# A change to a kernel

A Trainium2 kernel in Tile. Each change is traced through the code before it is run; then its result is given, and at the end why.

## The inputs

From the reference program:

~~~python
D_MODEL = 1024
BATCH = 1
SEQ = 2048
DEPTH = 2
DEC_BATCH = 8
DEC_SEQ = 16
PAST_LEN = 128
CHUNK = 64
D_PLE = 256
A_HEADS = 8
A_KV_HEADS = 2
A_HEAD_DIM = 64
A_GROUP = A_HEADS // A_KV_HEADS
A_WIDTH = A_HEADS * A_HEAD_DIM
A_KV_WIDTH = A_KV_HEADS * A_HEAD_DIM
WINDOW = 128
WINDOW_CHUNKS = WINDOW // CHUNK
ROT_DIM = A_HEAD_DIM // 4
ROPE_THETA = 500000.0
B_HEADS = 4
B_KEY_DIM = 64
B_VAL_DIM = 128
B_QK_WIDTH = B_HEADS * B_KEY_DIM
B_WIDTH = B_HEADS * B_VAL_DIM
GATE_RANK = 16
GATE_TAU = 16.0
GLA_BLOCK = 16
D_MIX = A_WIDTH + B_WIDTH
IN_SPLITS = (A_WIDTH, A_KV_WIDTH, A_KV_WIDTH, A_WIDTH, B_QK_WIDTH, B_QK_WIDTH, B_WIDTH, B_WIDTH, GATE_RANK)
IN_COLS = sum(IN_SPLITS)
NEG_INF = -1e30
kernel_name = "hymba_swa_sink_gla_streaming_step"
_drawn_inputs = setup_inputs
def setup_inputs(seed: int = 0) -> dict:
    key = jax.random.key(seed)
    ks = jax.random.split(key, 20)
    f32 = jnp.float32
    nrm = lambda k, shape, s: jax.random.normal(k, shape, f32) * s
    swa_rows = min(WINDOW, PAST_LEN)
    return {
        "x_prompt": nrm(ks[0], (BATCH, SEQ, D_MODEL), 1.0),
        "x_sample": nrm(ks[1], (DEC_BATCH, DEC_SEQ, D_MODEL), 1.0),
        "cache_k": nrm(ks[2], (DEPTH, DEC_BATCH, swa_rows, A_KV_HEADS, A_HEAD_DIM), 1.0),
        "cache_v": nrm(ks[3], (DEPTH, DEC_BATCH, swa_rows, A_KV_HEADS, A_HEAD_DIM), 1.0),
        "state_gla": nrm(ks[4], (DEPTH, DEC_BATCH, B_HEADS, B_KEY_DIM, B_VAL_DIM), 0.5),
        "p_prompt": nrm(ks[5], (DEPTH, BATCH, SEQ, D_PLE), 1.0),
        "p_sample": nrm(ks[6], (DEPTH, DEC_BATCH, DEC_SEQ, D_PLE), 1.0),
        "norm_g": 1.0 + nrm(ks[7], (DEPTH, D_MODEL), 0.02),
        "w_in": nrm(ks[8], (DEPTH, D_MODEL, IN_COLS), D_MODEL ** -0.5),
        "q_norm_g": 1.0 + nrm(ks[9], (DEPTH, A_HEAD_DIM), 0.02),
        "k_norm_g": 1.0 + nrm(ks[10], (DEPTH, A_HEAD_DIM), 0.02),
        "sinks": nrm(ks[11], (DEPTH, A_HEADS), 0.5),
        "w_gate_up": nrm(ks[12], (DEPTH, GATE_RANK, B_QK_WIDTH), GATE_RANK ** -0.5),
        "b_gate": nrm(ks[13], (DEPTH, B_QK_WIDTH), 0.1),
        "gla_norm_g": 1.0 + nrm(ks[14], (DEPTH, B_VAL_DIM), 0.02),
        "w_out": nrm(ks[15], (DEPTH, D_MIX, D_MODEL), D_MIX ** -0.5),
        "pe_norm_g": 1.0 + nrm(ks[16], (DEPTH, D_MODEL), 0.02),
        "w_pe": nrm(ks[17], (DEPTH, D_PLE, D_MODEL), D_PLE ** -0.5),
        "w_pg": nrm(ks[18], (DEPTH, D_MODEL, D_MODEL), D_MODEL ** -0.5),
    }
def setup_inputs(seed=0):
    import zlib
    import numpy as np
    out = dict(_drawn_inputs(seed))
    spreads = {}
    factors = {'q_norm_g': 33.356, 'sinks': 200.0, 'gla_norm_g': 5.758, 'pe_norm_g': 48.473}
    for name, (base, spread) in spreads.items():
        noise = np.random.default_rng([zlib.crc32(name.encode()), seed]).standard_normal(out[name].shape)
        drawn = base * np.exp(spread * noise) if base else spread * noise
        out[name] = __import__('jax').numpy.asarray(drawn.astype(out[name].dtype))
    for name, factor in factors.items():
        out[name] = (out[name] * factor).astype(out[name].dtype)
    return out
~~~

## The kernel

This version passes the check below. Parts that the changes do not touch are left out, as marked.

~~~python
from collections import deque
from contextlib import ExitStack
import concourse.bass as bass
import concourse.tile as tile
from concourse import mybir
from concourse._compat import with_exitstack
F32 = mybir.dt.float32
F32R = mybir.dt.float32r
U8 = mybir.dt.uint8
ACTF = mybir.ActivationFunctionType
ALU = mybir.AluOpType
AX = mybir.AxisListType
DEPTH = 2
TT = 128
NT = 17
NP = 16
KD = 8
GROUPS = [[0, 1, 2], [3, 4, 5, 6], [7, 8, 9, 10], [11, 12, 13], [14, 15, 16]]
GC = (0, 3)
Z = dict(eg=0, gk=2, yp=1, ym=6, pga=1, pqk=1, pvb=2, pgb=3, pG=3, pgb0=0, lanes=2, keepk=1, keepq=-1, tga=2, wo=-1,
         y1=1, y2=1, y3=1, ya=1, yb=1, raw=4, hx=4, vbe=2, po0=6, wah=0, th=3)
GMAX = 512
# ... lines 23 to 33 left out
C_ID, C_COS, C_SIN, C_OH = 0, 128, 128 + NT * 16, 128 + 2 * NT * 16
C_TOT = C_OH + 8
# ... lines 36 to 38 left out
def hybrid_step(ctx: ExitStack, tc: tile.TileContext, a: dict, o: dict):
    nc = tc.nc
    V, A, G, PE, SP = nc.vector, nc.scalar, nc.gpsimd, nc.tensor, nc.sync
    const = ctx.enter_context(tc.tile_pool(name="const", bufs=1))
    xt_p = ctx.enter_context(tc.tile_pool(name="xt", bufs=1))
# ... lines 44 to 52 stand in the diff
    ab3 = [const.tile([128, 96], F32, name=f"ab{i}") for i in range(3)]
    mk = const.tile([128, 2, 128], U8, name="mk")
    ones_r = const.tile([128, 128], F32R, name="ones_r")
    epst = const.tile([128, 1], F32, name="epst")
    onet = const.tile([128, 1], F32, name="onet")
    mhalf = const.tile([128, 8], F32, name="mhalf")
    at_sb = [const.tile([128, 4, 128], F32, name=f"at{i}") for i in range(2)]
    kc = const.tile([128, 128], F32, name="kc")
    vc = const.tile([128, 128], F32, name="vc")
    ident = cst[:, C_ID:C_ID + 128]
    vb_p = ctx.enter_context(tc.tile_pool(name="vbp", bufs=1))
    hbuf = dram.tile([128, KD, NT * TT], F32, name="hbuf")
    def cos_of(t):
        return cst[:, C_COS + 16 * t:C_COS + 16 * t + 16]
    def sin_of(t):
        return cst[:, C_SIN + 16 * t:C_SIN + 16 * t + 16]
    def ptt(out, in0, in1, op1, eng=None):
        (eng or G).tensor_tensor(out=out, in0=in0, in1=in1, op=op1)
    def pm(n=512):
        return ps_m.tile([128, n], F32, tag="mm", name="mm")
# ... lines 73 to 84 stand in the diff
    for l in range(DEPTH):
        for gi in range(len(GROUPS)):
            for nm, wd in IN_BLOCKS:
                off = IN_OFF[nm][0]
                plan.append((l, gi, nm, 8, wd, a["w_in"][l, :, off:off + 8 * wd].rearrange("p (k c) -> p k c", k=8)))
            for b in range(4):
                plan.append((l, gi, f"o{b}", 8, 256, a["w_out"][l, :, b]))
# ... lines 92 to 95 left out
    for bi, (_, _, nm, K, wd, src) in enumerate(plan):
        for k0 in range(0, K, 2):
# ... lines 98 to 108 left out
    def w_dma(upto):
        while st["dma"] < min(upto, len(pieces)):
            bi, k0, src, wd = pieces[st["dma"]]
# ... lines 112 to 115 left out
    def w_split(n=1):
        for _ in range(n):
# ... lines 118 to 120 left out
            bi, k0, _, wd = pieces[i]
# ... lines 122 to 150 left out
        for _ in range(n):
# ... lines 152 to 173 left out
        A.activation(out=ah[:, 0, :n], in_=acc[:, :n], func=ACTF.Copy)
# ... lines 175 to 177 left out
        ps = pt([128, n])
        PE.matmul(out=ps, lhsT=ones_r, rhs=ah[:, 0, :n], start=True, stop=False)
# ... lines 180 to 182 left out
        A.activation(out=y[:, :n], in_=ps, func=ACTF.Ln, bias=epst)
        A.activation(out=y[:, :n], in_=y[:, :n], func=ACTF.Exp, scale=-0.5)
        V.tensor_tensor(out=r[:, :n], in0=y[:, :n], in1=y[:, :n], op=ALU.mult)
        V.scalar_tensor_tensor(out=r[:, :n], in0=ps, scalar=EPS, in1=r[:, :n], op0=ALU.add, op1=ALU.mult)
        V.tensor_scalar(out=r[:, :n], in0=r[:, :n], scalar1=-0.5, scalar2=1.5, op0=ALU.mult, op1=ALU.add)
        V.tensor_tensor(out=r[:, :n], in0=r[:, :n], in1=y[:, :n], op=ALU.mult)
# ... lines 189 to 191 left out
        V.tensor_tensor(out=pd[:, :nt], in0=ps.rearrange("p (t i) -> p t i", i=TT),
                        in1=ident.unsqueeze(1).to_broadcast([128, nt, TT]), op=ALU.mult)
        c = const.tile([128, 6, 4], F32, tag="cols", name="cols", bufs=2)
        V.tensor_reduce(out=c[:, 5, :nt], in_=pd[:, :nt], axis=AX.X, op=ALU.add)
        G.tensor_scalar(out=c[:, 5, :nt], in0=c[:, 5, :nt], scalar1=EPS, scalar2=None, op0=ALU.add)
        G.tensor_tensor(out=c[:, 0, :nt], in0=c[:, 5, :nt], in1=mhalf[:, :nt], op=ALU.pow)
        G.tensor_scalar(out=c[:, 1, :nt], in0=c[:, 0, :nt], scalar1=0.5, scalar2=None, op0=ALU.mult)
        G.tensor_scalar(out=c[:, 2, :nt], in0=c[:, 5, :nt], scalar1=EPS, scalar2=None, op0=ALU.mult)
        G.tensor_scalar(out=c[:, 3, :nt], in0=c[:, 5, :nt], scalar1=4.0 / 128, scalar2=None, op0=ALU.mult)
        G.tensor_scalar(out=c[:, 4, :nt], in0=c[:, 5, :nt], scalar1=4 * EPS, scalar2=None, op0=ALU.mult)
# ... lines 202 to 204 left out
    def acc_square(pool, acc, src, n, first, eng=None):
# ... lines 206 to 214 left out
    def prep_x(pool, l, gi, slot, out, whole=False):
# ... lines 216 to 219 left out
        if whole:
            full = pool.tile([128, KD, n], F32, tag="hfull", name="hfull", bufs=1)
# ... lines 222 to 225 left out
        def load(k):
            if whole:
                return full[:, k, :]
            t = pool.tile([128, GMAX], F32, tag="hx", name="hx", bufs=Z["hx"])
            SP.dma_start(out=t[:, :n], in_=src[:, k, t0:t0 + n])
            return t
# ... lines 232 to 272 left out
    def unit_b(xt, w, ti, c0, cn, ps_=None):
        ps = (ps_ or pm)(cn)
# ... lines 275 to 278 left out
    def unit_a(xt, w, m, s0, sn, ps_=None, gate=None):
        ps = (ps_ or pm)(sn)
        c = slice(m * 128, m * 128 + 128)
        mm3(ps, gate=gate, sides=[(w[:, 0, k, c], w[:, 1, k, c], xt[k // 4][:, k % 4, 0, s0:s0 + sn], xt[k // 4][:, k % 4, 1, s0:s0 + sn])
                 for k in range(KD)])
        return ps
    def phase_in(l, gi, ip, xn, mslot, S_in):
        tiles = GROUPS[gi]
# ... lines 287 to 289 left out
        kT = ip.tile([128, nt + 1, 128], F32, tag="kT", name="kT", bufs=1)
        vT = ip.tile([128, nt + 1, 128], F32, tag="vT", name="vT", bufs=1)
# ... lines 292 to 294 left out
        abT = ip.tile([96, GMAX], F32R, tag="ga_t", name="abT", bufs=Z["th"])
        qs = xt_p.tile([128, 2, 4, 512], F32, tag=f"{mslot}1", name="qs")
        qT = qs[:, 0]
# ... lines 298 to 303 left out
        def is_sample(t):
            return t == NP
        def qk_norm(ps, nh, g, ti, y=None):
            t = tiles[ti]
            w = nh * 64
            sq = ip.tile([128, 256], F32, tag="qsq", name="qsq", bufs=1)
# ... lines 310 to 342 left out
        for ti, t in enumerate(tiles):
# ... lines 344 to 368 left out
            rstd_rows(xn[3], ip.tile([128, GMAX], F32, tag="ga_t", name="nyx", bufs=Z["th"]), rb, n)
        for b in range(2):
            w = w_get(l, gi, f"q{b}")
            yq = ip.tile([128, 4, 4, 64], F32, tag="E", name="yq", bufs=2)
            for ti, t in enumerate(tiles):
# ... lines 374 to 377 left out
                def fin(ti=ti, t=t, y=y, b=b):
# ... lines 379 to 381 left out
                    C = 8 if is_sample(t) else 2
                    A.activation(out=qT[:, ti].rearrange("p (c j i) -> p j c i", c=C, j=4)[:, 2 * b:2 * b + 2],
                                 in_=p.rearrange("p j (c i) -> p j c i", c=C), func=ACTF.Copy)
                late.append(fin)
                tick(nt + Z["keepq"])
                if b == GC[0] and ti == min(GC[1], nt - 1):
                    late.append(lambda: gate_chain(l, ip, nt, n, subs, abT, bs, tiles))
        while len(late) > nt + Z["keepq"]:
            late.popleft()()
# ... lines 391 to 419 stand in the diff
            for e in range(4):
                wd = P.shape[2] if wd_of is None else wd_of[e % 2]
                p0 = 0 if wd_of is None else 128 - 64 * (e % 2)
                V.tensor_scalar(out=P[:, e, p0:p0 + wd], in0=P[:, e, p0:p0 + wd], scalar1=den[:, 0, e:e + 1], scalar2=0.5,
                                op0=ALU.mult, op1=ALU.mult)
        def gate_mix(ot, ti, C):
            tmp = ip.tile([128, 4, 128], F32, tag="ga_t", name="ga_t", bufs=Z["th"])
# ... lines 427 to 436 stand in the diff
            t = tiles[ti]
            first = t == 0
            ptf = ip.tile([128, 2, 2, 256], F32, tag="ptf", name="ptf", bufs=2)
            pth = ip.tile([128, 2, 256], F32, tag="pth", name="pth", bufs=2)
# ... lines 441 to 447 stand in the diff
                    if first:
# ... lines 449 to 458 stand in the diff
                ph = pt([128, 2, 128])
                for g in range(2):
                    Pc = P[:, 2 * g:2 * g + 2, :].rearrange("p c k -> p (c k)")
                    if not first:
                        PE.transpose(out=pf[:, 0, g, :], in_=Pc[:, 0:128], identity=ident)
                    PE.transpose(out=pf[:, 1, g, :], in_=Pc[:, 256:384], identity=ident)
                    m = 64 if first else 128
                    PE.transpose(out=ph[0:m, g, :], in_=Pc[:, 128:128 + m], identity=ident)
                h = slice(hp * 128, hp * 128 + 128)
                if first:
                    A.activation(out=ptf[:, 1, :, h], in_=pf[:, 1], func=ACTF.Copy)
                else:
                    A.activation(out=ptf[:, :, :, h].rearrange("p c g r -> p (c g) r"), in_=pf.rearrange("p c g r -> p (c g) r"), func=ACTF.Copy)
                hs = slice(0, 64) if first else slice(0, 128)
                V.tensor_copy(pth[hs, :, h], ph[hs])
                for _ in range(Z["yb"]):
# ... lines 475 to 498 stand in the diff
            ckT = ip.tile([128, 8, 128], F32, tag="E", name="ckT", bufs=2)
            cv = ip.tile([128, 8, 128], F32, tag="E", name="cv", bufs=2)
            vo = [ip.tile([16, 4, 128], F32, tag="sgb", name=f"vo{i}", bufs=2) for i in range(2)]
            SP.dma_start(out=ckT, in_=a["ckT"][l])
            SP.dma_start(out=cv, in_=a["cv"][l])
            for b in range(8):
                SP.dma_start(out=vo[b // 4][:, b % 4, :], in_=vT[b * 16:b * 16 + 16, ti + 1, :])
            yield
            pts = []
            ptfs = ip.tile([128, 2, 512], F32, tag="ptf", name="ptf", bufs=2)
            ptfs = [ptfs[:, 0], ptfs[:, 1]]
# ... lines 510 to 529 stand in the diff
                for e in range(4):
                    PE.transpose(out=pf[:, e, :], in_=P[:, e, 0:128], identity=ident)
                    PE.transpose(out=po[0:16, e, :], in_=P[:, e, 128:144], identity=ident)
                ptf = ptfs[g]
                pto = ip.tile([16, 512], F32, tag="on", name="pto", bufs=2)
                A.activation(out=ptf, in_=pf.rearrange("p e r -> p (e r)"), func=ACTF.Copy)
                V.tensor_copy(pto, po[0:16].rearrange("p e r -> p (e r)"))
                pts.append((ptf, pto))
# ... lines 538 to 552 stand in the diff
        if is_sample(tiles[-1]):
            aorder = aorder[-1:] + aorder[:-1]
        for ti, t in aorder:
            bg.append(attn_sample(ti) if is_sample(t) else attn_prompt(ti))
        def silu2(out, ps, n_, half):
            th = ip.tile([128, 512], F32, tag="ga_t", name="th", bufs=Z["th"])
            A.activation(out=th[:, :n_], in_=ps, func=ACTF.Tanh, scale=half)
            V.scalar_tensor_tensor(out=out, in0=th[:, :n_], scalar=1.0, in1=ps, op0=ALU.add, op1=ALU.mult)
# ... lines 561 to 574 left out
        for b, nm in enumerate(("qb", "kb")):
            w = w_get(l, gi, nm)
            for m in range(2):
                for si, (s0, sn) in enumerate(subs):
# ... lines 579 to 581 left out
                    pv = ps.rearrange("p (t i) -> p t i", i=TT)
                    rv = rb[:, s0:s0 + sn].rearrange("p (t i) -> p t i", i=TT)
                    if b == 0:
                        ev = V.scalar_tensor_tensor(out=dst, in0=pv, scalar=0.125, in1=rv, op0=ALU.mult, op1=ALU.mult)
                        if m <= Z["eg"]:
                            done["egate"] = ev.ins
                    else:
                        V.tensor_tensor(out=dst, in0=pv, in1=rv, op=ALU.mult)
                    pump(Z["pqk"])
        def gla_exps(ti):
            b = bs[:, ti]
            qv, kv = qkb[:, 0, ti], qkb[:, 1, ti]
# ... lines 594 to 599 stand in the diff
            def v4(x, q):
                return x.rearrange("p h (q i) -> p (h q) i", q=q)
            if sample:
                b4 = v4(b, 8)
                V.tensor_tensor(out=v4(E[:, 2], 8), in0=b4[:, :, 15:16].to_broadcast([128, 16, 16]), in1=b4, op=ALU.subtract)
                A.activation(out=E[:, 0], in_=b, func=ACTF.Exp, scale=1.0 / 16)
                A.activation(out=E[:, 1], in_=b, func=ACTF.Exp, scale=-1.0 / 16)
                A.activation(out=E[:, 2], in_=E[:, 2], func=ACTF.Exp, scale=1.0 / 16)
                dec = ip.tile([128, 2, 8], F32, tag="dec8", name="dec8", bufs=1)
                G.tensor_copy(dec.rearrange("p h b -> p (h b)"), v4(E[:, 0], 8)[:, :, 15])
# ... lines 610 to 616 stand in the diff
            r2 = b2[:, :, 31:32].to_broadcast([128, 4, 32])
            a2 = v4(ar[:, 1], 2)
            V.tensor_tensor(out=a2[:, :, 0:32], in0=r2, in1=b2[:, :, 0:32], op=ALU.subtract)
            V.tensor_tensor(out=a2[:, :, 32:64], in0=b2[:, :, 32:64], in1=r2, op=ALU.subtract)
            r1 = b[:, :, 63:64].to_broadcast([128, 2, 64])
            V.tensor_tensor(out=ar[:, 2, :, 0:64], in0=r1, in1=b[:, :, 0:64], op=ALU.subtract)
            V.tensor_tensor(out=ar[:, 2, :, 64:128], in0=b[:, :, 64:128], in1=r1, op=ALU.subtract)
# ... lines 624 to 628 left out
            dec = ip.tile([128, 2, 1], F32, tag="dec", name="dec", bufs=2)
# ... lines 630 to 636 left out
            ptt(E[:, 3, :, 64:128], E[:, 3, :, 64:128], qv[:, :, 64:128], ALU.mult)
            V.tensor_tensor(out=E[:, 4], in0=E[:, 4], in1=kv, op=ALU.mult)
            ptt(E[:, 5], E[:, 5], qv, ALU.mult)
# ... lines 640 to 659 stand in the diff
                G.memset(at, 0.0)
                m = mk[:, 1]
            else:
# ... lines 663 to 670 stand in the diff
            ke = ip.tile([128, 256], F32, tag="ke", name="ke", bufs=3 if is_sample(tiles[-1]) else 2)
            A.activation(out=ke, in_=pk, func=ACTF.Copy)
            return at, ke
        def gla_norm_gate(po, sgb, ti):
# ... lines 675 to 687 stand in the diff
            if mixes[1] is None:
                assert done["attn"] == nt
                mixes[1] = xt_p.tile([128, 4, 2, GMAX], F32R, tag=f"{mslot}1", name="mix1")
            s = slice(ti * TT, ti * TT + TT)
            p = pt([128, 4, 128])
            for h in range(4):
                PE.transpose(out=p[:, h, :], in_=on[:, h, :], identity=ident)
            gg = vec[:, l, V_GG:V_GG + 1]
            A.activation(out=mixes[1][:, :, 0, s], in_=p, func=ACTF.Copy, scale=gg)
            V.scalar_tensor_tensor(out=mixes[1][:, :, 1, s], in0=p, scalar=gg, in1=mixes[1][:, :, 0, s],
                                   op0=ALU.mult, op1=ALU.subtract)
        def gla_prompt(ti, sgb):
# ... lines 700 to 712 stand in the diff
                PE.matmul(out=pu[hs, hp, :], lhsT=ke[:, h * 64:h * 64 + 64], rhs=vt[:, h * 128:h * 128 + 128],
                          start=True, stop=True)
            S2 = const.tile([128, 2, 128], F32, tag="S", name="S", bufs=2)
            for hp in range(2):
                V.scalar_tensor_tensor(out=S2[:, hp, :], in0=S[:, hp, :], scalar=dec[:, hp], in1=pu[:, hp, :],
                                       op0=ALU.mult, op1=ALU.add)
            done["S"] = S2
            if tiles[ti] == NP - 1:
                SP.dma_start(out=o["sp"][l], in_=S2)
            for _ in range(Z["y2"]):
                yield
            on = gla_norm_gate(po, sgb[ti], ti)
            for _ in range(Z["y3"]):
# ... lines 726 to 775 stand in the diff
        def gla(ti, sgb):
            with tc.issue_after(done["egate"]):
                E, dec = gla_exps(ti)
            for _ in range(Z["y1"]):
                yield
# ... lines 781 to 787 stand in the diff
            for ti in order:
                with tc.issue_after(done["egate"]):
                    E, dec = gla_exps(ti)
                for _ in range(Z["y1"]):
                    yield
                at, ke = gla_scores(ti, E)
                done["g2"][ti] = (E, dec, at, ke)
                yield
        def gla_post(ti, sgb):
# ... lines 797 to 803 stand in the diff
        for b in range(2):
            w = w_get(l, gi, f"vb{b}")
            for ti in range(nt):
# ... lines 807 to 821 left out
        for ti in order:
# ... lines 823 to 825 left out
        for ti in order:
            sgb = ip.tile([128, 512], F32, tag="sgb", name="sgb", bufs=2)
            for b, w in enumerate((w0, w1)):
                ps = unit_b(xt, w, ti, 0, 256)
                silu2(sgb[:, b * 256:b * 256 + 256], ps, 256, cols[:, 1, ti:ti + 1])
                if b == 1:
                    sgbs[ti] = sgb
                pump(Z["pgb"])
        drain()
        return mixes, done["S"]
# ... lines 836 to 842 stand in the diff
                mz = ip.tile([128, 512], F32, tag="ga_t", name="zm", bufs=Z["th"])
                A.activation(out=e[:, :sn], in_=ps, func=ACTF.Abs, bias=bgt)
                V.tensor_scalar(out=mz[:, :sn], in0=ps, scalar1=bgt, scalar2=0.0, op0=ALU.add, op1=ALU.min)
                A.activation(out=e[:, :sn], in_=e[:, :sn], func=ACTF.Exp, scale=-1.0)
                A.activation(out=e[:, :sn], in_=e[:, :sn], func=ACTF.Ln, bias=onet)
                for ti in range(s0 // TT, (s0 + sn) // TT):
                    step = 16 if tiles[ti] == NP else TT
                    for u in range(ti * TT, ti * TT + TT, step):
# ... lines 851 to 856 stand in the diff
        subs = subs_of(n)
        src = a["h"] if l == 0 else hbuf
        dst = o["y"] if l == DEPTH - 1 else hbuf
# ... lines 860 to 863 left out
        SP.dma_start(out=pr[:, :, :n], in_=a["p"][l, :, :, t0:t0 + n])
        def load(m):
            t = gp.tile([128, GMAX], F32, tag="hl", name="hl", bufs=3)
            SP.dma_start(out=t[:, :n], in_=src[:, m, t0:t0 + n])
            return t
        q = [load(0), load(1)]
        A.activation(out=phl[:, 0, :, :n], in_=pr[:, :, :n], func=ACTF.Copy, scale=0.5)
        V.scalar_tensor_tensor(out=phl[:, 1, :, :n], in0=pr[:, :, :n], scalar=0.5, in1=phl[:, 0, :, :n],
                               op0=ALU.mult, op1=ALU.subtract)
# ... lines 873 to 904 left out
        def evac(mt, pe, ps):
            th = gp.tile([128, 512], F32, tag="gth", name="gth", bufs=2)
            ot = gp.tile([128, GMAX], F32, tag="ot", name="ot", bufs=2)
# ... lines 908 to 948 left out
    with tc.tile_pool(name="p0", bufs=1, reuse_waits="tile") as pp:
        SP.dma_start(out=vec, in_=a["vec"])
# ... lines 951 to 956 left out
        SP.dma_start(out=cst, in_=a["cst"])
        wg = pp.tile([96, DEPTH, 256], F32, name="wg")
        G.memset(wg, 0.0)
        for p0 in (0, 32, 64):
            SP.dma_start(out=wg[p0:p0 + 16], in_=a["wgu"])
        for i, _ in enumerate(px):
# ... lines 963 to 965 left out
        SP.dma_start(out=mkf, in_=a["mk"])
        V.tensor_copy(mk, mkf)
        A.activation(out=wgu, in_=wg, func=ACTF.Copy)
# ... lines 969 to 974 stand in the diff
            S = const.tile([128, 2, 128], F32, tag="S", name="S", bufs=2)
            G.memset(S, 0.0)
        with tc.tile_pool(name=f"ip{i}", bufs=1, reuse_waits="tile") as ip:
            mixes, S = phase_in(l, gi, ip, xt, ms, S)
        nxt = None
        if i + 1 < len(seq):
# ... lines 981 to 986 stand in the diff
    g = {k: np.asarray(v) for k, v in inputs.items()}
    c = np.ascontiguousarray
    def fm(x):
        return c(x.reshape(x.shape[0], -1, 128).transpose(2, 1, 0))
    h = fm(np.concatenate([g["x_prompt"].reshape(2048, 1024), g["x_sample"].reshape(128, 1024)], 0))
    p = c(np.stack([fm(np.concatenate([g["p_prompt"][l].reshape(2048, 256), g["p_sample"][l].reshape(128, 256)], 0))
# ... lines 993 to 997 left out
    def pair(nm, j):
        return rng(nm, 64 * j, 64) + rng(nm, 64 * (4 + j), 64)
# ... lines 1000 to 1009 left out
    for nm, wd in IN_BLOCKS:
# ... lines 1011 to 1036 left out
    cst = np.zeros((128, C_TOT), f)
    cst[:, C_ID:C_ID + 128] = np.eye(128, dtype=f)
    half = 8
# ... lines 1040 to 1055 left out
    cv = g["cache_v"].transpose(0, 2, 1, 3, 4).reshape(DEPTH, 128, 8, 128)
    s0 = g["state_gla"].reshape(DEPTH, 8, 2, 128, 128).transpose(0, 1, 3, 2, 4)
    return dict(h=h, p=p, w_in=w_in, w_out=w_out, w_pg=w_pg, w_pe=w_pe, wgu=wgu, vec=vec, cst=cst, mk=mk,
                ckT=c(ck), cv=c(cv), s0=c(s0))
_OUTS = dict(y=(128, 8, 2176), kp=(DEPTH, 128, 128), vp=(DEPTH, 128, 128), sp=(DEPTH, 128, 2, 128),
             ks=(DEPTH, 128, 128), vs=(DEPTH, 128, 128), ss=(DEPTH, 8, 128, 2, 128))
def kernel(**inputs):
# ... lines 1063 to 1068 left out
    arrays, ins, outs = {}, {}, {}
    for name, x in _prepare(inputs).items():
        arrays[f"in_{name}_dram"] = x
        ins[name] = nc.dram_tensor(f"in_{name}_dram", x.shape, _mybir.dt.from_np(x.dtype), kind="ExternalInput").ap()
    for name, shape in _OUTS.items():
        outs[name] = nc.dram_tensor(f"out_{name}_dram", shape, _mybir.dt.float32, kind="ExternalOutput").ap()
# ... lines 1075 to 1090 left out
~~~

## The check

Each version is built for the chip and then run in the instruction-level simulator with its race detector on. The run must end, and the outputs must be finite and agree with the reference within bounds. A version can fail by a data race, a semaphore race, a deadlock, NaN or inf, wrong values, a read of memory that it has not written, or a refusal by the build. The simulator fills memory that was never written with NaN and refuses most reads of bytes that still belong to an earlier tile. Tile gives a tile its slot at its first write; tiles of one tag take their slots in the order in which the code first writes them, while other ready work may be reordered; a deadlock over slots is found when the kernel is built.

## Change 1, to the kernel above

~~~diff
--- before.py
+++ after.py
@@ -44,9 +44,18 @@
     w_p = ctx.enter_context(tc.tile_pool(name="w", bufs=2))
     dram = ctx.enter_context(tc.tile_pool(name="dram", bufs=1, space=bass.MemoryType.DRAM))
     ps_m = ctx.enter_context(tc.tile_pool(name="ps_m", bufs=2, space=bass.MemoryType.PSUM))
-    ps_s = ctx.enter_context(tc.tile_pool(name="ps_s", bufs=2, space=bass.MemoryType.PSUM))
     ps_t = ctx.enter_context(tc.tile_pool(name="ps_t", bufs=2, space=bass.MemoryType.PSUM))
-    ps_o = ctx.enter_context(tc.tile_pool(name="ps_o", bufs=2, space=bass.MemoryType.PSUM))
+    banks = dict(pool=None, stack=None, n=0)
+    def banks_as(kind):
+        if banks["stack"] is not None:
+            banks["stack"].close()
+            banks["stack"] = None
+        if kind is None:
+            return
+        banks["n"] += 1
+        banks["stack"] = ExitStack()
+        banks["pool"] = banks["stack"].enter_context(
+            tc.tile_pool(name=f"ps_{kind}{banks['n']}", bufs=1, space=bass.MemoryType.PSUM, reuse_waits="tile"))
     cst = const.tile([128, C_TOT], F32, name="cst")
     vec = const.tile([128, DEPTH, V_TOT], F32, name="vec")
     wgu = const.tile([96, DEPTH, 256], F32R, name="wgu")
@@ -73,12 +82,14 @@
     rot = [0]
     def pw(n=512):
         rot[0] += 1
-        p, tg = ((ps_m, "mm"), (ps_s, "s"), (ps_m, "mm"), (ps_o, "o"), (ps_s, "s"), (ps_o, "o"))[rot[0] % 6]
-        return p.tile([128, n], F32, tag=tg, name="pw")
-    def po2(shape):
-        return [ps_o.tile(shape, F32, tag="o", name="o") for _ in range(2)]
-    def ps2(shape):
-        return [ps_s.tile(shape, F32, tag="s", name="s") for _ in range(2)]
+        if rot[0] % 3 == 1:
+            return pm(n)
+        return banks["pool"].tile([128, 512], F32, tag="w", name="pw", bufs=4)[:, :n]
+    def pair(tag):
+        return banks["pool"].tile([128, 2, 512], F32, tag=tag, name=tag, bufs=1)
+    def chain(prev, **kw):
+        with tc.issue_after(prev[0]) if prev[0] is not None else ExitStack():
+            prev[0] = PE.matmul(**kw).ins
     def pt(shape):
         return ps_t.tile(shape, F32, tag="t", name="t")
     plan = []
@@ -391,29 +402,26 @@
         if tiles[-1] < NP - 1:
             G.tensor_copy(kc, kT[:, nt, :])
             G.tensor_copy(vc, vT[:, nt, :])
+        banks_as("p")
         done = dict(attn=0, ga=False, S=S_in, g2={})
-        def softmax(ps_list, P, sink4, wd_of, nco):
+        def softmax(ps, P, sink4, wd_of):
             mx = ip.tile([128, 4], F32, tag="mx", name="mx", bufs=2)
             nm = ip.tile([128, 4], F32, tag="nm", name="nm", bufs=2)
             den = ip.tile([128, 2, 4], F32, tag="den", name="den", bufs=2)
-            for i, ps in enumerate(ps_list):
-                if wd_of is None:
-                    V.tensor_reduce(out=mx[:, 2 * i:2 * i + 2], in_=ps, axis=AX.X, op=ALU.max)
-                else:
-                    for c in range(2):
-                        V.tensor_reduce(out=mx[:, 2 * i + c:2 * i + c + 1], in_=ps[:, c, :wd_of[c]], axis=AX.X, op=ALU.max)
-            V.scalar_tensor_tensor(out=mx.rearrange("p (i c) -> p i c", c=2), in0=mx.rearrange("p (i c) -> p i c", c=2),
-                                   scalar=0.125, in1=sink4, op0=ALU.mult, op1=ALU.max)
+            mv = mx.rearrange("p (i c) -> p i c", c=2)
+            if wd_of is None:
+                V.tensor_reduce(out=mv, in_=ps, axis=AX.X, op=ALU.max)
+            else:
+                for c in range(2):
+                    V.tensor_reduce(out=mv[:, :, c], in_=ps[:, :, c, :wd_of[c]], axis=AX.X, op=ALU.max)
+            V.scalar_tensor_tensor(out=mv, in0=mv, scalar=0.125, in1=sink4, op0=ALU.mult, op1=ALU.max)
             V.tensor_scalar(out=nm, in0=mx, scalar1=-1.0, scalar2=None, op0=ALU.mult)
-            V.tensor_tensor(out=den[:, 1].rearrange("p (i c) -> p i c", c=2), in0=sink4,
-                            in1=mx.rearrange("p (i c) -> p i c", c=2), op=ALU.subtract)
-            for i, ps in enumerate(ps_list):
-                for c in range(2):
-                    e = 2 * i + c
-                    wd = ps.shape[2] if wd_of is None else wd_of[c]
-                    p0 = 0 if wd_of is None else 128 - 64 * c
-                    A.activation(out=P[:, e, p0:p0 + wd], in_=ps[:, c, :wd], func=ACTF.Exp, scale=0.125,
-                                 bias=nm[:, e:e + 1], accum_out=den[:, 0, e:e + 1])
+            V.tensor_tensor(out=den[:, 1].rearrange("p (i c) -> p i c", c=2), in0=sink4, in1=mv, op=ALU.subtract)
+            for e in range(4):
+                wd = ps.shape[3] if wd_of is None else wd_of[e % 2]
+                p0 = 0 if wd_of is None else 128 - 64 * (e % 2)
+                A.activation(out=P[:, e, p0:p0 + wd], in_=ps[:, e // 2, e % 2, :wd], func=ACTF.Exp, scale=0.125,
+                             bias=nm[:, e:e + 1], accum_out=den[:, 0, e:e + 1])
             A.activation(out=den[:, 1], in_=den[:, 1], func=ACTF.Exp)
             V.tensor_tensor(out=den[:, 0], in0=den[:, 0], in1=den[:, 1], op=ALU.add)
             V.reciprocal(out=den[:, 0], in_=den[:, 0])
@@ -427,10 +435,10 @@
             s = slice(ti * TT, ti * TT + TT)
             tv = tmp.rearrange("p j (c i) -> p j c i", c=C)
             sv = sga[:, :, s].rearrange("p j (c i) -> p j c i", c=C)
-            n_ = C // len(ot)
-            for i, x in enumerate(ot):
+            n_ = C // 2
+            for i in range(2):
                 c = slice(i * n_, i * n_ + n_)
-                V.tensor_tensor(out=tv[:, :, c], in0=x.rearrange("p (c j i) -> p j c i", c=n_, j=4), in1=sv[:, :, c], op=ALU.mult)
+                V.tensor_tensor(out=tv[:, :, c], in0=ot[:, i].rearrange("p (c j i) -> p j c i", c=n_, j=4), in1=sv[:, :, c], op=ALU.mult)
             A.activation(out=mix0[:, :, 0, s], in_=tmp, func=ACTF.Copy)
             ptt(mix0[:, :, 1, s], tmp, mix0[:, :, 0, s], ALU.subtract)
         def attn_prompt(ti):
@@ -441,7 +449,8 @@
             kk = kT.rearrange("p s c -> p (s c)")
             for hp in range(2):
                 P = ip.tile([128, 4, 192], F32, tag="P", name="P", bufs=2)
-                lst = [ps_s.tile([128, 2, 192], F32, tag="s", name="s") for g in range(2)]
+                lst = pair("s")[:, :, :384].rearrange("p g (c k) -> p g c k", c=2)
+                pv = [None]
                 for c in range(2):
                     k0 = ti * 128 + 64 * c
                     wd = 192
@@ -449,10 +458,10 @@
                         k0, wd = 128, 64 + 64 * c
                     for g in range(2):
                         gs = slice(g * 64, g * 64 + 64)
-                        PE.matmul(out=lst[g][:, c, :wd], lhsT=qT[gs, ti, c * 256 + hp * 128:c * 256 + hp * 128 + 128],
-                                  rhs=kk[gs, k0:k0 + wd], start=True, stop=True)
+                        chain(pv, out=lst[:, g, c, :wd], lhsT=qT[gs, ti, c * 256 + hp * 128:c * 256 + hp * 128 + 128],
+                              rhs=kk[gs, k0:k0 + wd], start=True, stop=True)
                 sink = vec[:, l, V_SP + hp:V_SP + 4:2].unsqueeze(2).to_broadcast([128, 2, 2])
-                softmax(lst, P, sink, [64, 128] if first else None, 4)
+                softmax(lst, P, sink, [64, 128] if first else None)
                 for _ in range(Z["ya"]):
                     yield
                 pf = pt([128, 2, 2, 128])
@@ -475,24 +484,23 @@
                     yield
             while not done["ga"]:
                 yield
-            ot = po2([128, 256])
+            ot = pair("o")[:, :, :256]
+            pv = [None]
             for c in range(2):
-                fs = ti + c
                 full = not (first and c == 0)
                 half = not (first and c == 1)
                 for g in range(2):
                     gs = slice(g * 64, g * 64 + 64)
                     if full:
-                        PE.matmul(out=ot[c][gs], lhsT=vT[:, fs, gs], rhs=ptf[:, c, g], start=True, stop=not half)
+                        chain(pv, out=ot[gs, c], lhsT=vT[:, ti + c, gs], rhs=ptf[:, c, g], start=True, stop=not half)
             for c in range(2):
-                hf = ti + 1 - c
                 full = not (first and c == 0)
                 half = not (first and c == 1)
                 hr = slice(c * 64, c * 64 + 64)
                 for g in range(2):
                     gs = slice(g * 64, g * 64 + 64)
                     if half:
-                        PE.matmul(out=ot[c][gs], lhsT=vT[hr, hf, gs], rhs=pth[hr, g], start=not full, stop=True)
+                        chain(pv, out=ot[gs, c], lhsT=vT[hr, ti + 1 - c, gs], rhs=pth[hr, g], start=not full, stop=True)
             gate_mix(ot, ti, 2)
             done["attn"] += 1
         def attn_sample(ti):
@@ -510,20 +518,18 @@
             for g in range(2):
                 gs = slice(g * 64, g * 64 + 64)
                 P = ip.tile([128, 4, 192], F32, tag="P", name="P", bufs=2)[:, :, 0:144]
-                lst = []
+                lst = pair("s")[:, :, :288].rearrange("p i (c k) -> p i c k", c=2)
                 for i in range(2):
-                    ps = ps_s.tile([128, 2, 144], F32, tag="s", name="s")
                     for c in range(2):
                         for bl in range(2):
                             b = (2 * i + c) * 2 + bl
                             q = qT[gs, ti, b * 64:b * 64 + 64]
                             os = slice(bl * 64, bl * 64 + 64)
-                            PE.matmul(out=ps[os, c, 0:128], lhsT=q, rhs=ckT[gs, b, :], start=True, stop=True)
-                            PE.matmul(out=ps[os, c, 128:144], lhsT=q, rhs=kT[gs, ti + 1, b * 16:b * 16 + 16],
+                            PE.matmul(out=lst[os, i, c, 0:128], lhsT=q, rhs=ckT[gs, b, :], start=True, stop=True)
+                            PE.matmul(out=lst[os, i, c, 128:144], lhsT=q, rhs=kT[gs, ti + 1, b * 16:b * 16 + 16],
                                       start=True, stop=True)
-                    lst.append(ps)
                 sink = vec[:, l, V_SS + g:V_SS + g + 1].unsqueeze(2).to_broadcast([128, 2, 2])
-                softmax(lst, P, sink, None, 4)
+                softmax(lst, P, sink, None)
                 yield
                 pf = pt([128, 4, 128])
                 po = pt([128, 4, 128])
@@ -538,15 +544,20 @@
                 yield
             while not done["ga"]:
                 yield
-            ot = po2([128, 256])
-            for g in range(2):
-                gs = slice(g * 64, g * 64 + 64)
-                ptf, pto = pts[g]
-                for b in range(8):
-                    c = slice(b * 64, b * 64 + 64)
-                    d = ot[b // 4][gs, (b % 4) * 64:(b % 4) * 64 + 64]
-                    PE.matmul(out=d, lhsT=cv[:, b, gs], rhs=ptf[:, c], start=True, stop=False)
-                    PE.matmul(out=d, lhsT=vo[b // 4][:, b % 4, gs], rhs=pto[:, c], start=False, stop=True)
+            ot = pair("o")[:, :, :256]
+            pv = [None]
+            for b in range(8):
+                for g in range(2):
+                    gs = slice(g * 64, g * 64 + 64)
+                    bc = slice((b % 4) * 64, (b % 4) * 64 + 64)
+                    chain(pv, out=ot[gs, b // 4, bc], lhsT=cv[:, b, gs], rhs=pts[g][0][:, b * 64:b * 64 + 64],
+                          start=b % 4 == 0, stop=False, skip_group_check=True)
+            for b in range(8):
+                for g in range(2):
+                    gs = slice(g * 64, g * 64 + 64)
+                    bc = slice((b % 4) * 64, (b % 4) * 64 + 64)
+                    chain(pv, out=ot[gs, b // 4, bc], lhsT=vo[b // 4][:, b % 4, gs], rhs=pts[g][1][:, b * 64:b * 64 + 64],
+                          start=False, stop=True, skip_group_check=True)
             gate_mix(ot, ti, 8)
             done["attn"] += 1
         aorder = list(enumerate(tiles))
@@ -594,6 +605,8 @@
             sample = is_sample(tiles[ti])
             if sample:
                 E = ip.tile([128, 3, 2, 128], F32, tag="P", name="Es", bufs=2)
+                Em = ip.tile([128, 2, 2, 128], F32, tag="ptf", name="Em", bufs=2)
+                G.memset(Em, 0.0)
             else:
                 E = ip.tile([128, 6, 2, 128], F32, tag="E", name="E", bufs=2)
                 ar = E[:, 1:5]
@@ -610,7 +623,10 @@
                 V.tensor_tensor(out=E[:, 0], in0=E[:, 0], in1=qv, op=ALU.mult)
                 V.tensor_tensor(out=E[:, 1], in0=E[:, 1], in1=kv, op=ALU.mult)
                 ptt(E[:, 2], E[:, 2], kv, ALU.mult)
-                return E, dec
+                for par in range(2):
+                    G.tensor_copy(Em[:, par].rearrange("p h (c two i) -> p two h c i", two=2, i=16)[:, par],
+                                  E[:, 0].rearrange("p h (c two i) -> p two h c i", two=2, i=16)[:, par])
+                return (E, Em), dec
             b4 = v4(b, 4)
             V.tensor_tensor(out=v4(ar[:, 0], 4), in0=b4, in1=b4[:, :, 15:16].to_broadcast([128, 8, 32]), op=ALU.subtract)
             b2 = v4(b, 2)
@@ -640,20 +656,28 @@
             return E, dec
         def gla_scores(ti, E):
             sample = is_sample(tiles[ti])
-            pa = ps2([128, 2, 128])
+            if sample:
+                E = E[0]
+            pa = pair("s")[:, :, :256].rearrange("p e (h t) -> p e h t", h=2)
             both = [slice(0, 64), slice(64, 128)]
+            pv = [None]
             for hp in range(2):
-                for e, hs in enumerate(both):
-                    PE.matmul(out=pa[e][:, hp, :], lhsT=E[hs, 1, hp, :], rhs=E[hs, 0, hp, :], start=True, stop=True)
+                for i in range(4):
+                    q = slice(32 * i, 32 * i + 32)
+                    k = slice(0, 64 if i < 2 and not sample else 128)
+                    for e, hs in enumerate(both):
+                        chain(pv, out=pa[q, e, hp, k], lhsT=E[hs, 1, hp, q], rhs=E[hs, 0, hp, k], start=True, stop=True)
                 if sample:
                     continue
                 for i in range(2):
                     for e, hs in enumerate(both):
-                        PE.matmul(out=pa[e][64 * i:64 * i + 32, hp, 64 * i + 32:64 * i + 64],
-                                  lhsT=E[hs, 2, hp, 64 * i:64 * i + 32], rhs=E[hs, 2, hp, 64 * i + 32:64 * i + 64],
-                                  start=True, stop=True)
-                for e, hs in enumerate(both):
-                    PE.matmul(out=pa[e][0:64, hp, 64:128], lhsT=E[hs, 3, hp, 0:64], rhs=E[hs, 3, hp, 64:128],
+                        chain(pv, out=pa[64 * i:64 * i + 32, e, hp, 64 * i + 32:64 * i + 64],
+                              lhsT=E[hs, 2, hp, 64 * i:64 * i + 32], rhs=E[hs, 2, hp, 64 * i + 32:64 * i + 64],
+                              start=True, stop=True)
+                for i in range(2):
+                    q = slice(32 * i, 32 * i + 32)
+                    for e, hs in enumerate(both):
+                        chain(pv, out=pa[q, e, hp, 64:128], lhsT=E[hs, 3, hp, q], rhs=E[hs, 3, hp, 64:128],
                               start=True, stop=True)
             if sample:
                 at = ip.tile([128, 4, 128], F32, tag="P", name="ats", bufs=2)
@@ -663,8 +687,7 @@
                 at = at_sb[ti % 2]
                 m = mk[:, 0]
             av = at.rearrange("p (hp e) t -> p e hp t", e=2)
-            for e in range(2):
-                V.copy_predicated(av[:, e], m.unsqueeze(1).to_broadcast([128, 2, 128]), pa[e])
+            V.copy_predicated(av, m.unsqueeze(1).unsqueeze(1).to_broadcast([128, 2, 2, 128]), pa)
             pk = pt([128, 256])
             for hp in range(2):
                 PE.transpose(out=pk[:, hp * 128:hp * 128 + 128], in_=E[:, 2 if sample else 4, hp, :], identity=ident)
@@ -675,13 +698,13 @@
             ss = ip.tile([128, 4], F32, tag="gss", name="gss", bufs=2)
             gq = ip.tile([128, 128], F32, tag="gsq", name="gsq", bufs=1)
             for h in range(4):
-                A.activation(out=gq, in_=po[h % 2][:, h // 2, :], func=ACTF.Square, accum_out=ss[:, h:h + 1])
+                A.activation(out=gq, in_=po[:, h % 2, h // 2, :], func=ACTF.Square, accum_out=ss[:, h:h + 1])
             G.tensor_scalar(out=ss, in0=ss, scalar1=cols[:, 3, ti:ti + 1], scalar2=cols[:, 4, ti:ti + 1],
                             op0=ALU.mult, op1=ALU.add)
             G.tensor_tensor(out=ss, in0=ss, in1=mhalf[:, 0:4], op=ALU.pow)
             on = ip.tile([128, 4, 128], F32, tag="on", name="on", bufs=2)
             for h in range(4):
-                V.scalar_tensor_tensor(out=on[:, h, :], in0=po[h % 2][:, h // 2, :], scalar=ss[:, h:h + 1],
+                V.scalar_tensor_tensor(out=on[:, h, :], in0=po[:, h % 2, h // 2, :], scalar=ss[:, h:h + 1],
                                        in1=sgb[:, h * 128:h * 128 + 128], op0=ALU.mult, op1=ALU.mult)
             return on
         def gla_out(on, ti):
@@ -700,13 +723,15 @@
             E, dec, at, ke = done["g2"].pop(ti)
             S = done["S"]
             vt = vb[:, ti]
-            po = po2([128, 2, 128])
-            for hp in range(2):
-                for h in (2 * hp, 2 * hp + 1):
-                    PE.matmul(out=po[h % 2][:, hp, :], lhsT=at[:, h, :], rhs=vt[:, h * 128:h * 128 + 128], start=True, stop=False)
-                for h in (2 * hp, 2 * hp + 1):
-                    hs = slice((h % 2) * 64, (h % 2) * 64 + 64)
-                    PE.matmul(out=po[h % 2][:, hp, :], lhsT=E[hs, 5, hp, :], rhs=S[hs, hp, :], start=False, stop=True)
+            po = pair("o")[:, :, :256].rearrange("p e (h t) -> p e h t", h=2)
+            pv = [None]
+            for h in range(4):
+                chain(pv, out=po[:, h % 2, h // 2, :], lhsT=at[:, h, :], rhs=vt[:, h * 128:h * 128 + 128], start=h < 2, stop=False,
+                      skip_group_check=True)
+            for h in range(4):
+                hs = slice((h % 2) * 64, (h % 2) * 64 + 64)
+                chain(pv, out=po[:, h % 2, h // 2, :], lhsT=E[hs, 5, h // 2, :], rhs=S[hs, h // 2, :], start=False, stop=True,
+                      skip_group_check=True)
             pu = pt([128, 2, 128])
             for h in range(4):
                 hp, hs = h // 2, slice((h % 2) * 64, (h % 2) * 64 + 64)
@@ -726,50 +751,50 @@
                 yield
             gla_out(on, ti)
         def gla_sample(ti, sgb):
-            E, dec, at, ke = done["g2"].pop(ti)
+            (E, Em), dec, at, ke = done["g2"].pop(ti)
             vt = vb[:, ti]
-            pT = ps2([128, 2, 128])
-            s0 = []
+            done["busy"] = True
+            po = pair("o")[:, :, :256].rearrange("p e (h t) -> p e h t", h=2)
+            pv = [None]
             def load(b):
                 x = ip.tile([128, 2, 128], F32, tag="qy", name="s0", bufs=4)
                 SP.dma_start(out=x, in_=a["s0"][l, b])
                 return x
-            q = [load(0), load(1)]
-            for b in range(8):
-                x = q.pop(0)
-                bc = slice(b * 16, b * 16 + 16)
-                for h in range(4):
-                    hp, hs = h // 2, slice((h % 2) * 64, (h % 2) * 64 + 64)
-                    PE.matmul(out=pT[h % 2][:, hp, bc], lhsT=x[hs, hp, :], rhs=E[hs, 0, hp, bc], start=True, stop=True)
-                km = ip.tile([128, 256], F32, tag="qsq", name="km", bufs=1)
-                G.tensor_scalar(out=km, in0=ke, scalar1=cst[:, C_OH + b:C_OH + b + 1], scalar2=None, op0=ALU.mult)
-                pu = pt([128, 2, 128])
-                for h in range(4):
-                    hp, hs = h // 2, slice((h % 2) * 64, (h % 2) * 64 + 64)
-                    PE.matmul(out=pu[hs, hp, :], lhsT=km[:, h * 64:h * 64 + 64], rhs=vt[:, h * 128:h * 128 + 128],
+            q = [load(b) for b in range(4)]
+            for h in range(4):
+                chain(pv, out=po[:, h % 2, h // 2, :], lhsT=at[:, h, :], rhs=vt[:, h * 128:h * 128 + 128], start=h < 2, stop=False,
+                      skip_group_check=True)
+            for c in range(4):
+                xs = [q.pop(0), q.pop(0)]
+                tc32 = slice(c * 32, c * 32 + 32)
+                for b in range(2):
+                    for h in range(4):
+                        hs = slice((h % 2) * 64, (h % 2) * 64 + 64)
+                        chain(pv, out=po[tc32, h % 2, h // 2, :], lhsT=Em[hs, b, h // 2, tc32], rhs=xs[b][hs, h // 2, :],
+                              start=False, stop=b == 1, skip_group_check=True)
+                pu = pt([128, 2, 2, 128])
+                for b in range(2):
+                    km = ip.tile([128, 256], F32, tag="km", name="km", bufs=2)
+                    G.tensor_scalar(out=km, in0=ke, scalar1=cst[:, C_OH + 2 * c + b:C_OH + 2 * c + b + 1], scalar2=None, op0=ALU.mult)
+                    for h in range(4):
+                        hp, hs = h // 2, slice((h % 2) * 64, (h % 2) * 64 + 64)
+                        chain(pv, out=pu[hs, b, hp, :], lhsT=km[:, h * 64:h * 64 + 64], rhs=vt[:, h * 128:h * 128 + 128],
                               start=True, stop=True)
-                sn = ip.tile([128, 2, 128], F32, tag="pth", name="sn", bufs=2)
-                for hp in range(2):
-                    V.scalar_tensor_tensor(out=sn[:, hp, :], in0=x[:, hp, :], scalar=dec[:, hp, b:b + 1],
-                                           in1=pu[:, hp, :], op0=ALU.mult, op1=ALU.add)
-                SP.dma_start(out=o["ss"][l, b], in_=sn)
-                if b + 2 < 8:
-                    q.append(load(b + 2))
+                for b in range(2):
+                    sn = ip.tile([128, 2, 128], F32, tag="pth", name="sn", bufs=2)
+                    for hp in range(2):
+                        V.scalar_tensor_tensor(out=sn[:, hp, :], in0=xs[b][:, hp, :], scalar=dec[:, hp, 2 * c + b:2 * c + b + 1],
+                                               in1=pu[:, b, hp, :], op0=ALU.mult, op1=ALU.add)
+                    SP.dma_start(out=o["ss"][l, 2 * c + b], in_=sn)
+                if c < 2:
+                    q += [load(2 * c + 4), load(2 * c + 5)]
                 yield
             while sgb[ti] is None:
                 yield
-            po = po2([128, 2, 128])
-            oT = ip.tile([128, 4, 128], F32, tag="ga_t", name="ga_t", bufs=Z["th"])
-            ov = oT.rearrange("p (hp e) t -> p e hp t", e=2)
-            for e in range(2):
-                A.activation(out=ov[:, e], in_=pT[e], func=ACTF.Copy)
-            for h in range(4):
-                hp = h // 2
-                PE.matmul(out=po[h % 2][:, hp, :], lhsT=at[:, h, :], rhs=vt[:, h * 128:h * 128 + 128], start=True, stop=False)
-                PE.matmul(out=po[h % 2][:, hp, :], lhsT=oT[:, h, :], rhs=ident, start=False, stop=True)
             for _ in range(Z["y2"]):
                 yield
             on = gla_norm_gate(po, sgb[ti], ti)
+            done["busy"] = False
             for _ in range(Z["y3"]):
                 yield
             gla_out(on, ti)
@@ -781,7 +806,7 @@
             at, ke = gla_scores(ti, E)
             done["g2"][ti] = (E, dec, at, ke)
             yield
-            while sgb[ti] is None and not is_sample(tiles[ti]):
+            while (sgb[ti] is None or done.get("busy")) and not is_sample(tiles[ti]):
                 yield
             yield from (gla_sample if is_sample(tiles[ti]) else gla_prompt)(ti, sgb)
         def gla_pre(order):
@@ -797,7 +822,7 @@
             while len(done["g2"]) < nt and not done.get("pre"):
                 yield
             done["pre"] = True
-            while sgb[ti] is None and not is_sample(tiles[ti]):
+            while (sgb[ti] is None or done.get("busy")) and not is_sample(tiles[ti]):
                 yield
             yield from (gla_sample if is_sample(tiles[ti]) else gla_prompt)(ti, sgb)
         vb = vb_p.tile([128, 4, 512], F32, tag="vb", name="vb", bufs=1)
@@ -836,7 +861,7 @@
     def gate_chain(l, ip, nt, n, subs, abT, bs, tiles):
         for hp in range(2):
             for s0, sn in subs:
-                ps = ps_s.tile([128, sn], F32, tag="s", name="pz")
+                ps = pw(sn)
                 PE.matmul(out=ps, lhsT=wgu[:, l, hp * 128:hp * 128 + 128], rhs=abT[:, s0:s0 + sn], start=True, stop=True)
                 bgt = vec[:, l, V_BG + hp:V_BG + hp + 1]
                 e = ip.tile([128, 512], F32, tag="ga_t", name="ze", bufs=Z["th"])
@@ -851,6 +876,7 @@
                         V.tensor_tensor_scan(out=bs[:, ti, hp, u - ti * TT:u - ti * TT + step], data0=mz[:, u - s0:u - s0 + step],
                                              data1=e[:, u - s0:u - s0 + step], initial=0.0, op0=ALU.add, op1=ALU.subtract)
     def phase_out(l, gi, gp, mixes, xslot, nxt):
+        banks_as("w")
         tiles = GROUPS[gi]
         n = len(tiles) * TT
         t0 = tiles[0] * TT
@@ -969,6 +995,7 @@
         V.tensor_tensor(out=wgu[64:96], in0=wg[64:96], in1=wgu[64:96], op=ALU.subtract)
     xt = nx
     S = None
+    banks_as("w")
     for i, (l, gi) in enumerate(seq):
         xs, ms = slots[i % 2], slots[1 - i % 2]
         if gi == 0:
@@ -981,6 +1008,7 @@
             nxt = (*seq[i + 1], ms)
         with tc.tile_pool(name=f"gp{i}", bufs=1, reuse_waits="tile") as gp:
             xt = phase_out(l, gi, gp, mixes, xs, nxt)
+    banks_as(None)
 def _prepare(inputs):
     import numpy as np
     f = np.float32
~~~

### Trace

1. The hunks, in order.
- Pools `ps_s` and `ps_o` go; `banks_as(kind)` closes and reopens one PSUM pool.
- `pw` draws from `pm` or tag "w" (bufs=4); `pair(tag)` is one `[128, 2, 512]` PSUM tile, bufs=1; `chain` adds `issue_after` edges.
- `banks_as("p")` inside `phase_in`; `softmax` and `gate_mix` take one pair tile.
- `attn_prompt`, `attn_sample`: tags "s" and "o"; in `attn_sample` new `start` flags.
- `gla_exps`: new `Em` on tag "ptf".
- `gla_scores`: 32-partition pieces, one `copy_predicated`.
- `gla_norm_gate`, `gla_prompt`: pair tile `po`, `start=h < 2`.
- `gla_sample`: accumulates into `po`, new tag "km", four loads ahead, flag `busy`.
- `gla`, `gla_post`: yield on `busy`.
- `gate_chain`: `pw(sn)`. `phase_out`, main loop: `banks_as("w")`, `banks_as(None)`.

2. Bank count. `ps_m` 2 and `ps_t` 2 stay. Kind "w": 4 slots of 512 fp32, 4 banks. Kind "p": "s" and "o" at 4096 bytes per partition, 2 banks each. Total 8 in either kind, provided no "w" tile is drawn from a "p" pool. `late.popleft()` runs while `len(late) > nt + Z["keepq"]`; the queue ends with `fin` closures, and the `gate_chain` lambda (b = 0) is popped before `banks_as("p")`. Whether `unit_a`/`unit_b` receive `pw` after that point is in lines left out. The new `pu = pt([128, 2, 2, 128])` is 2048 bytes, exactly one bank.

3. Pool order. The "p" pool opens inside `ip` and closes in `phase_out`, after `ip` has closed and while `gp` is open. The pools do not nest. PSUM and SBUF are different memories; how the builder treats this is not printed.

4. `attn_prompt` scores. Row tiles g = 0, 1 write `lst[:, g, ...]`, bank g, 384 of 512 columns. The Trainium skill, page "PSUM — Partial Sum Buffer", says different row tiles must not write one bank at once; here each has its own bank. With `first`, widths 64 and 128 are written and `ps[:, :, c, :wd_of[c]]` reads just those. In the output, `ot[gs, c]` is bank c; g = 0 starts partitions 0–63, g = 1 partitions 64–127, so neither start clears the other's quadrants. The half matmuls use rows `hr` by c, into bank c.

5. `attn_sample` output. b = 0 starts bank 0 for each g; b = 1..3 find columns 64–255 clear and overwrite; b = 4 starts bank 1. The second loop adds `vo` terms where bits are now set. Sums match the old groups. `gla_prompt` likewise: h = 0 starts bank 0, h = 1 bank 1, h = 2, 3 overwrite columns 128–255, then the `S` terms add, rows 0–63 into bank 0 and 64–127 into bank 1.

6. `gla_sample` values. `Em[:, par]` holds `E[:, 0]` in token blocks of parity `par`, zero elsewhere by `G.memset(Em, 0.0)`. For c = 0, `tc32` = 0:32 holds sequences 0 and 1; `Em[hs, 0]` is non-zero on tokens 0–15, `Em[hs, 1]` on 16–31. For c = 3, tokens 96–127 take `xs` = loads 6, 7. Both add onto the set bits from the `at` matmuls. Tag "qy" has 4 slots: `xs` of trip c is last read by the `sn` lines before `load(2 * c + 4)`. `dec` index `2 * c + b` runs 0..7.

7. Slots of "ptf" (2). The sample group is [14, 15, 16]; `Em` is written on GpSimd after an older "ptf" tile is released by `chain` matmuls that wait for `done["ga"]`. `Em` lives until `gla_sample`. Whether every attention generator has finished before `gla_exps` is traced depends on lines left out. Tag "o" has one slot: `gla_prompt` yields only `Z["y2"]` = 1 time before `gla_norm_gate`, and `busy` holds prompts back during `gla_sample`. No cycle shows in the printed lines.

8. `gla_scores`, what is written. Bank e holds `pa[:, e, hp, :]` at columns hp·128 onward. For a prompt tile, per hp and e:
- i = 0: partitions 0–31, columns 0:64; i = 1: partitions 32–63, columns 0:64.
- i = 2, 3: `k = slice(0, 64 if i < 2 and not sample else 128)` gives 0:128, partitions 64–127.
- `E[hs, 2]` pieces overwrite [0:32, 32:64] and [64:96, 96:128].
- `E[hs, 3]` pieces write partitions 0–63, columns 64:128.
All 128 × 128 entries are written before `copy_predicated` reads `pa`, so no unwritten byte is read. Every matmul has `start=True`, and nothing accumulates.

9. `gla_scores`, are the written values finite? `ar[:, 0]` is `b4` minus `b4[:, :, 15:16]`, each token referred to the middle of its own 32-block, so exponents stay within about 16 gate steps over 16. Pairs from different blocks give meaningless but finite products. Entries [64:128, 0:64] and the lower triangle were computed by the old full matmul too, and `mk[:, 0]` drops them in the predicated copy. The kept entries are: diagonal blocks from `E[hs, 1]`·`E[hs, 0]`, [0:32, 32:64] and [64:96, 96:128] from `E[hs, 2]`, [0:64, 64:128] from `E[hs, 3]`. These are the old sources, and the overwrite order holds: the Trainium skill, page "TensorE: Matmul & The Clock Gate", says matmuls start and end in program order.

10. Operand legality. `copy_predicated` now has 3 free dims: `av` as (e, hp, t), the mask with steps (0, 0, 1), `pa` with steps (512, 128, 1), one PSUM input spanning two banks. The Trainium skill, page "Advanced Engine Details and Errata", says trn2 can read several banks in one instruction. `tensor_reduce` reads `ps` as (g, c, k), again 3 free dims. Outputs at partitions 0, 32, 64, 96 are legal column tiles. `G` touches only SBUF in the new lines: `Em`, `E`, `km`, `ke`, `cst`.

11. Shared banks across engines. ScalarE and VectorE both read `lst` and `po`; each is one tile, and Tile serialises same-bank pairs of two engines within a tile. The `pu` matmuls use all 128 rows, so no row-tile conflict arises. In `attn_sample`, g = 0 and g = 1 use different rows but successive tiles of the single "s" slot, separated by the release after `softmax`.

12. SBUF. Tag "km" adds 2 × 1024 bytes per partition; `Em` at 2048 bytes fits a "ptf" slot of 4096. The total cannot be formed from printed lines.

13. Weighing. No printed line gives a wrong value, an unwritten read or an unordered access. What remains rests on unseen lines: non-nested PSUM pools and SBUF growth (build), then slot order on "o" and "ptf" (deadlock). The riskiest new access is the add into `po[tc32, ...]` without `start`; `start=h < 2` followed by the overwriting h = 2, 3 matmuls closes it. The forecast is a pass.

Verdict before the run: it passes the check (chance of passing: 58 in 100).

### Result

The version passed the check.

## Why change 1 passed

A near version read memory that it had not written, or went out of bounds:

~~~text
RuntimeError: Attempt to read data for psum tensor s_1518 (id: 58) accessed memory that's potentially conflicting with
  - s_1284 (line 89, id: 50)
~~~

From that version to this one:

~~~diff
--- before.py
+++ after.py
@@ -665,6 +665,7 @@
                 for i in range(4):
                     q = slice(32 * i, 32 * i + 32)
+                    k = slice(0, 64 if i < 2 and not sample else 128)
                     for e, hs in enumerate(both):
-                        chain(pv, out=pa[q, e, hp, q], lhsT=E[hs, 1, hp, q], rhs=E[hs, 0, hp, q], start=True, stop=True)
+                        chain(pv, out=pa[q, e, hp, k], lhsT=E[hs, 1, hp, q], rhs=E[hs, 0, hp, k], start=True, stop=True)
                 if sample:
                     continue
@@ -687,6 +688,5 @@
                 m = mk[:, 0]
             av = at.rearrange("p (hp e) t -> p e hp t", e=2)
-            for e in range(2):
-                V.copy_predicated(av[:, e], m.unsqueeze(1).to_broadcast([128, 2, 128]), pa[:, e])
+            V.copy_predicated(av, m.unsqueeze(1).unsqueeze(1).to_broadcast([128, 2, 2, 128]), pa)
             pk = pt([128, 256])
             for hp in range(2):
~~~

The weak place is `gla_scores`. `pair("s")` has `bufs=1`, so `pa` takes the two banks that an earlier "s" tile held, and `copy_predicated` names all 128 × 128 entries per `e` and `hp`, masked or not. The deciding rule is the check's: the simulator refuses most reads of bytes that still belong to an earlier tile, and this one, as the message says. It is not a rule from a skill page.

The near version wrote `pa[q, e, hp, q]`, only the four diagonal 32 × 32 blocks. For a prompt tile the `E[hs, 2]` pieces add two blocks and the `E[hs, 3]` pieces four, 10 of 16. The six blocks below the diagonal stayed unwritten; for the sample tile twelve did. Both names in the message, `s_1518` and `s_1284`, are "s" tiles, likely `pa` and an earlier holder of its slot.

`k = slice(0, 64 if i < 2 and not sample else 128)` closes this. Partitions 0–63 get columns 0:64 from it and 64:128 from `E[hs, 3]`; partitions 64–127 get 0:128; the sample tile gets 0:128 everywhere. Before the change, one full matmul into `pa[e][:, hp, :]` gave that cover.

On the chip the mask would likely have dropped the stale entries (not run), and the simulator pass settles nothing there.

The trace in hindsight. The forecast was right. Step 8 decided it, by listing the written blocks of `pa` and finding all 128 × 128 covered before `copy_predicated`; it ran only the prompt tile, and the sample tile is covered by `k` = 0:128. Step 13 ranked `po[tc32, ...]` as riskiest, while the near version broke at the `pa` cover. Steps 2, 3, 7 and 12 rested on left-out lines or the builder, and step 9's finiteness on a rough estimate of left-out lines. The pass settles, for build and simulator, the pool order, the SBUF growth from "km", slot order on "o" and "ptf", and the finiteness of the outputs; masked entries of `pa` never reach them.

To carry over. When one full matmul into a reused PSUM slot is split into pieces, list the partition × column blocks written in each branch and compare them with the whole access pattern of the reader; a masked `copy_predicated` still names every entry.
